# A change to a kernel

A Trainium2 kernel in Tile. Each change is traced through the code before it is run; then its result is given, and at the end why.

## The inputs

From the reference program:

~~~python
D_MODEL = 2048
BATCH = 1
SEQ = 256
DEPTH = 1
DEC_BATCH = 8
DEC_SEQ = 8
PAST_LEN = 2048
PAGE_SIZE = 128
D_MIX = 2 * D_MODEL
GATE_WIDTH = D_MIX // 2
GATE_HEADS = 16
GATE_HEAD_DIM = GATE_WIDTH // GATE_HEADS
CHUNK = 128
SSM_WIDTH = D_MIX - GATE_WIDTH
SSM_HEAD_DIM = 64
SSM_HEADS = SSM_WIDTH // SSM_HEAD_DIM
SSM_GROUPS = 4
SSM_STATE = 128
SSM_CONV = 4
SSM_CHUNK = 128
SSM_CONV_DIM = SSM_WIDTH + 2 * SSM_GROUPS * SSM_STATE
IN_DIM = 2 * GATE_WIDTH + SSM_WIDTH + SSM_CONV_DIM + SSM_HEADS
D_FF = 11 * D_MODEL // 4
FFN_CONV = 3
EPS = 1e-6
kernel_name = "hybrid_chunkmlp_ssd_convffn_step"
_drawn_inputs = setup_inputs
def setup_inputs(seed: int = 0) -> dict:
    key = jax.random.key(seed)
    ks = jax.random.split(key, 32)
    nrm = jax.random.normal
    f32 = jnp.float32
    dt0 = jnp.exp(jax.random.uniform(ks[12], (DEPTH, SSM_HEADS), f32, np.log(1e-3), np.log(1e-1)))
    return {
        "x_prompt": nrm(ks[0], (BATCH, SEQ, D_MODEL), f32),
        "x_sample": nrm(ks[1], (DEC_BATCH, DEC_SEQ, D_MODEL), f32),
        "state_ssm": 0.1 * nrm(ks[2], (DEPTH, DEC_BATCH, SSM_HEADS, SSM_HEAD_DIM, SSM_STATE), f32),
        "state_ssm_conv": nrm(ks[3], (DEPTH, DEC_BATCH, SSM_CONV - 1, SSM_CONV_DIM), f32),
        "state_ffn_conv": nrm(ks[4], (DEPTH, DEC_BATCH, FFN_CONV - 1, 2 * D_FF), f32),
        "norm_mix_pre": 1.0 + 0.1 * nrm(ks[5], (DEPTH, D_MODEL), f32),
        "w_in": nrm(ks[6], (DEPTH, D_MODEL, IN_DIM), f32) * D_MODEL ** -0.5,
        "gate_ln_g": 1.0 + 0.1 * nrm(ks[7], (DEPTH, GATE_WIDTH), f32),
        "gate_ln_b": 0.01 * nrm(ks[8], (DEPTH, GATE_WIDTH), f32),
        "gate_w_s": nrm(ks[9], (DEPTH, GATE_HEADS, CHUNK, CHUNK), f32) * CHUNK ** -0.5,
        "gate_b_s": 1.0 + 0.1 * nrm(ks[10], (DEPTH, GATE_HEADS, CHUNK), f32),
        "ssm_conv_w": nrm(ks[11], (DEPTH, SSM_CONV, SSM_CONV_DIM), f32) * SSM_CONV ** -0.5,
        "ssm_conv_b": 0.01 * nrm(ks[13], (DEPTH, SSM_CONV_DIM), f32),
        "ssm_dt_bias": dt0 + jnp.log(-jnp.expm1(-dt0)),
        "ssm_a_log": jnp.log(jax.random.uniform(ks[14], (DEPTH, SSM_HEADS), f32, 1.0, 16.0)),
        "ssm_d": 1.0 + 0.1 * nrm(ks[15], (DEPTH, SSM_HEADS), f32),
        "ssm_norm_w": 1.0 + 0.1 * nrm(ks[16], (DEPTH, SSM_WIDTH), f32),
        "w_out": nrm(ks[17], (DEPTH, D_MIX, D_MODEL), f32) * D_MIX ** -0.5,
        "norm_mix_post": 1.0 + 0.1 * nrm(ks[18], (DEPTH, D_MODEL), f32),
        "norm_ffn_pre": 1.0 + 0.1 * nrm(ks[19], (DEPTH, D_MODEL), f32),
        "ffn_w_up": nrm(ks[20], (DEPTH, D_MODEL, 2 * D_FF), f32) * D_MODEL ** -0.5,
        "ffn_conv_w": nrm(ks[21], (DEPTH, FFN_CONV, 2 * D_FF), f32) * FFN_CONV ** -0.5,
        "ffn_conv_b": 0.01 * nrm(ks[22], (DEPTH, 2 * D_FF), f32),
        "ffn_w_down": nrm(ks[23], (DEPTH, D_FF, D_MODEL), f32) * D_FF ** -0.5,
        "norm_ffn_post": 1.0 + 0.1 * nrm(ks[24], (DEPTH, D_MODEL), f32),
    }
def setup_inputs(seed=0):
    import zlib
    import numpy as np
    out = dict(_drawn_inputs(seed))
    spreads = {}
    factors = {'gate_ln_b': 5.747, 'ssm_conv_b': 3.861, 'ffn_conv_b': 6.964}
    for name, (base, spread) in spreads.items():
        noise = np.random.default_rng([zlib.crc32(name.encode()), seed]).standard_normal(out[name].shape)
        drawn = base * np.exp(spread * noise) if base else spread * noise
        out[name] = __import__('jax').numpy.asarray(drawn.astype(out[name].dtype))
    for name, factor in factors.items():
        out[name] = (out[name] * factor).astype(out[name].dtype)
    return out
~~~

## The kernel

This version passes the check below. Parts that the changes do not touch are left out, as marked.

~~~python
from contextlib import ExitStack, nullcontext
from itertools import chain, islice, repeat
import concourse.bass as bass
import concourse.tile as tile
from concourse import mybir
from concourse._compat import with_exitstack
from concourse.masks import make_block_diagonal, make_identity, make_lower_triangular, make_upper_triangular
F32 = mybir.dt.float32
F32R = mybir.dt.float32r
I32 = mybir.dt.int32
AF = mybir.ActivationFunctionType
ALU = mybir.AluOpType
PSUM = bass.MemoryType.PSUM
DRAM = bass.MemoryType.DRAM
P = 128
NP = 256
NB, TS = 8, 8
NS = NB * TS
NT = NP + NS
D = 2048
KD = D // P
DFF = 5632
NF = DFF // P
NH = 32
EPS = 1e-6
EARLY = 8
D_COL = 4 * KD + 120 + 8 * NF
U0, V0, Z0, X0, B0, C0, DT0 = 0, 2048, 4096, 6144, 8192, 8704, 9216
# ... lines 29 to 37 left out
):
    nc = tc.nc
    act, dve, pool, pe, sp = nc.scalar, nc.vector, nc.gpsimd, nc.tensor, nc.sync
    w_in, w_out, ffn_w_up, ffn_w_down = w_in[0], w_out[0], ffn_w_up[0], ffn_w_down[0]
    cp = ctx.enter_context(tc.tile_pool(name="cp", bufs=1))
    dr = ctx.enter_context(tc.tile_pool(name="dr", bufs=1, space=DRAM))
    wp = ctx.enter_context(tc.tile_pool(name="wp", bufs=3))
    tp = ctx.enter_context(tc.tile_pool(name="tp", bufs=2))
    mm = ctx.enter_context(tc.tile_pool(name="mm", bufs=4, space=PSUM))
    ms = ctx.enter_context(tc.tile_pool(name="ms", bufs=4, space=PSUM))
    def misc(name):
        return ms.tile([P, 512], F32, tag="ms", name=name)
    ident = cp.tile([P, P], F32, name="ident")
    with tc.high_priority(offset=200000):
        make_identity(nc, ident)
    ones = cp.tile([P, P], F32, name="ones")
    with tc.high_priority(offset=300000):
        dve.memset(ones, 1.0)
        ps = misc("early")
        for _ in range(EARLY):
            pe.matmul(ps[:, :P], ones, ones, start=True, stop=True)
    upper = cp.tile([P, P], F32, name="upper")
    later = cp.tile([P, P], F32, name="later")
    bd2 = cp.tile([P, P], F32, name="bd2")
    bsel = cp.tile([P, 4], F32, name="bsel")
    upper_s = cp.tile([P, NS], F32, name="upper_s")
    cmask = cp.tile([P, NB, 32], F32, name="cmask")
# ... lines 65 to 81 left out
    prm = cp.tile([P, cols.shape[1]], F32, name="prm")
    def col(i):
        return prm[:, i:i + 1]
    def first():
        return tc.high_priority(offset=200000)
    slab_load = []
    first_raw = []
    def slab(src):
        n = src.shape[2]
        with tc.high_priority(offset=100000):
            m = n * src.shape[1]
            raw = first_raw.pop(0) if first_raw else wp.tile([P, 1024], F32, tag="wraw", name="wraw", bufs=3)
            slab_load.append(sp.dma_start(raw[:, :m].rearrange("p (a n) -> p a n", n=n), src).ins)
            hi = wp.tile([P, 1024], F32R, tag="whi", name="whi", bufs=3)
            act.copy(hi[:, :m], raw[:, :m])
            lo = wp.tile([P, 1024], F32R, tag="wlo", name="wlo", bufs=3)
            dve.tensor_tensor(out=lo[:, :m], in0=raw[:, :m], in1=hi[:, :m].bitcast(F32), op=ALU.subtract)
        def block(k, c):
            o = k * n + c * P
            return hi[:, o:o + P], lo[:, o:o + P]
        return block
    def accumulate(ps, w, xhi, xlo, first, last):
        whi, wlo = w
        pe.matmul(ps, whi, xhi, start=first, stop=False)
        pe.matmul(ps, whi, xlo, start=False, stop=False)
        return pe.matmul(ps, wlo, xhi, start=False, stop=last).ins
    def rows_of(w, k0, nk, c0, n):
        return w[k0 * P:(k0 + nk) * P, c0:c0 + n].rearrange("(k p) n -> p k n", p=P)
    hT = [None, None]
    bg = []
    def tick():
        while bg:
            try:
                next(bg[0])
                return
            except StopIteration:
                bg.pop(0)
    def finish(task):
        while task in bg:
            tick()
    def project(w, c0, evac, width=512, spare=False, late=None, quiet=0, ready=None, small=0, after=None, ahead=1, rate=1, more=None, held=None):
        nb = width // P
        ps = [misc(f"ps_{c0}_{j}") if spare else mm.tile([P, 512], F32, tag="mm", name=f"ps_{c0}_{j}") for j in range(nb)]
        if more:
            ps += [misc(f"ps_{c0}_{j}") for j in range(nb, nb + 2)]
        def part(src, k0, nk, js):
            wb = slab(src)
            for c, j in enumerate(js):
                for k in range(nk):
                    kt = k0 + k
                    accumulate(ps[j][:, :NT], wb(k, c), hT[0][:, kt, :], hT[1][:, kt, :], kt == 0, kt == KD - 1)
                if kt == KD - 1 and late is None:
                    evac(j, ps[j])
            if k0 < KD - quiet:
                for _ in range(rate):
                    tick()
        cuts, k0 = [], 0
        if nb == 4:
            while k0 < KD - 4:
                cuts.append((k0, 1 if k0 < small else 2))
                k0 += cuts[-1][1]
        cuts += [(k, 4) for k in range(k0, KD, 4)]
        there = None
        for cut in cuts[:ahead] if ready else []:
            there = ready(*cut)
        for i, (k0, nk) in enumerate(cuts):
            with tc.issue_after(there or after) if there or after and i > 1 else nullcontext():
                if ready and i + ahead < len(cuts):
                    there = ready(*cuts[i + ahead])
                if nk < 4:
                    part(rows_of(w, k0, nk, c0, 512), k0, nk, range(4))
                    if more and k0 % 4 == 2:
                        with tc.issue_after(held[1]):
                            part(rows_of(w, k0 - 2, 4, more, 256), k0 - 2, 4, (4, 5))
                else:
                    for h in range(nb // 2):
                        part(rows_of(w, k0, 4, c0 + 256 * h, 256), k0, 4, (2 * h, 2 * h + 1))
                    if more:
                        part(rows_of(w, k0, 4, more, 256), k0, 4, (4, 5))
        if late is not None:
            late += [(evac, j, p) for j, p in enumerate(ps)]
    acc = None
    pd_last = []
    def chunk_out(w, ck, hi, lo, begins, done=None, rate=1):
        for nb in range(KD):
            if nb % 2 == 0:
                wb = slab(rows_of(w, 4 * ck, 4, P * nb, 256))
            ps = mm.tile([P, 512], F32, tag="mm", name=f"pd_{ck}_{nb}")
# ... lines 170 to 182 left out
    def rsqrt_of(ss, scale, n, rows=P):
        v = tp.tile([P, n], F32, tag=f"rs_v{n}", name="rs_v")[:rows]
        r = tp.tile([P, n], F32, tag=f"rs_r{n}", name="rs_r", bufs=3)[:rows]
        t = tp.tile([P, n], F32, tag=f"rs_t{n}", name="rs_t")[:rows]
        dve.tensor_scalar(out=v, in0=ss, scalar1=scale, scalar2=EPS, op0=ALU.mult, op1=ALU.add)
        dve.tensor_scalar(out=r.bitcast(I32), in0=v.bitcast(I32), scalar1=-0.5, scalar2=float(0x5F3759DF),
                          op0=ALU.mult, op1=ALU.add)
        for _ in range(3):
            dve.scalar_tensor_tensor(out=t, in0=v, scalar=-0.5, in1=r, op0=ALU.mult, op1=ALU.mult)
            dve.tensor_tensor(out=t, in0=t, in1=r, op=ALU.mult)
            ins = dve.scalar_tensor_tensor(out=r, in0=t, scalar=1.5, in1=r, op0=ALU.add, op1=ALU.mult).ins
        rsqrt_ins.append(ins)
        return r
    rsqrt_ins, sums_ins, spread_ins = [], [], []
    def rsqrt_by_root(ps, scale):
        v, w, r, s = (tp.tile([P, 3], F32, tag=f"rq_{n}", name=f"rs_{n}", bufs=1) for n in "vwrs")
        dve.tensor_scalar(out=v, in0=ps, scalar1=scale, scalar2=EPS, op0=ALU.mult, op1=ALU.add)
        act.activation(s, v, AF.Sqrt)
        dve.reciprocal(w, v)
        dve.tensor_tensor(out=r, in0=s, in1=w, op=ALU.mult)
        dve.scalar_tensor_tensor(out=v, in0=s, scalar=-0.5, in1=r, op0=ALU.mult, op1=ALU.mult)
        rsqrt_ins.append(dve.scalar_tensor_tensor(out=r, in0=v, scalar=1.5, in1=r, op0=ALU.add, op1=ALU.mult).ins)
        return r
    def root_table(behind):
        there = tp.tile([P, 1], F32, tag="there", name="root_there", bufs=1)
        with tc.issue_after(behind):
            act.activation(there, ones[:, 0:1], AF.Sqrt)
    def token_sums(sq, ps=None, more=False):
        begins = ps is None
        ps = misc("tsum") if begins else ps
        for c, o in enumerate((0, P, NT - P)):
            ins = pe.matmul(ps[:, c:c + 1], sq[:, o:o + P], ones[:, 0:1], start=begins and c == 0, stop=not more and c == 2).ins
        sums_ins.append(ins)
        return ps if more else ps[:, 0:3]
    def spread(r, out=None):
        ps = misc("spread")
        for c, o in ((2, NT - P), (0, 0), (1, P)):
            spread_ins.append(pe.transpose(ps[:, o:o + P], r[:, c:c + 1].to_broadcast([P, P]), ident).ins)
        if out is not None:
            act.copy(out, ps[:, :NT])
        return ps[:, :NT]
    def add_square(total, x, begins, adder=pool, place=("sq", 2)):
        if begins:
            return act.activation(total, x, AF.Square).ins
        sq = tp.tile([P, NT], F32, tag=place[0], name="sq", bufs=place[1])
        made = act.activation(sq, x, AF.Square).ins
        adder.tensor_tensor(out=total, in0=total, in1=sq, op=ALU.add)
        return made
    def squares_of(total):
        one, held = [], []
        def step(nb):
# ... lines 234 to 238 left out
            with first():
# ... lines 240 to 243 left out
                one.append(tp.tile([P, NT], F32, tag="sq", name="sq", bufs=2))
# ... lines 245 to 250 left out
    dacs_d = dr.tile([NH, NT + NS], F32, name="dacs_d")
    tot_d = dr.tile([NH, NB], F32, name="tot_d")
    xq_d = dr.tile([4, P, 2, 512], F32, name="xq_d")
    bsp_d = dr.tile([P, 2, 512], F32, name="bsp_d")
    tote_d = dr.tile([P, NH, NB], F32, name="tote_d")
    hp = ctx.enter_context(tc.tile_pool(name="hp", bufs=1))
    hT[0] = hp.tile([P, KD, NT], F32R, tag="h_hi", name="h_hi")
    hT[1] = hp.tile([P, KD, NT], F32R, tag="h_lo", name="h_lo")
    r1 = hp.tile([P, NT], F32, name="r1")
    acc = hp.tile([P, KD, NT], F32, name="acc_mix")
    d_col = prm[:, D_COL:D_COL + 16]
    bias_bc = cp.tile([P, NH], F32, name="bias_bc")
    a_bc = cp.tile([P, NH], F32, name="a_bc")
    prm_at = dict(zip(("norm", "sc", "fw0", "fw1", "fw2", "fb"),
                      ((0, KD, 2 * KD, 3 * KD), (4 * KD, 4 * KD + 96), *((4 * KD + 120 + 2 * NF * i,) for i in range(4)))))
    sst = cp.tile([P, 24, NB, 3], F32, name="sst")
    behind_r1 = []
    def params():
        with tc.issue_after(slab_load[-1]):
            sp.dma_start(prm, cols)
            sp.dma_start(sst, sconv)
            sp.dma_start(bias_bc, ssm_dt_bias[0:1, :].broadcast_to([P, NH]))
            sp.dma_start(a_bc, ssm_a_log[0:1, :].broadcast_to([P, NH]))
        there = tp.tile([P, 1], F32, tag="there", name="r1_there", bufs=1)
        behind_r1.append(pool.tensor_copy(there, r1[:, 0:1]).ins)
    def scaled(ps, func, out):
        ev = tp.tile([P, NT], F32, tag="pv", name="ev", bufs=4)
        with first():
            dve.tensor_tensor(out=ev, in0=ps[:, :NT], in1=r1, op=ALU.mult)
        act.activation(out, ev, func)
    def split(hi, lo, x, scale=None):
        if scale is None:
            act.copy(hi, x)
            dve.tensor_tensor(out=lo, in0=x, in1=hi.bitcast(F32), op=ALU.subtract)
        else:
            made = act.activation(hi, x, AF.Copy, scale=scale).ins
            dve.scalar_tensor_tensor(out=lo, in0=x, scalar=scale, in1=hi.bitcast(F32), op0=ALU.mult, op1=ALU.subtract)
            return made
    def out_parts(pool_, name):
        return (pool_.tile([P, 4, NT], F32R, tag=f"{name}hi", name=f"{name}hi"),
                pool_.tile([P, 4, NT], F32R, tag=f"{name}lo", name=f"{name}lo"))
    TOK = ((0, P), (P, P), (NP, NS))
    def by_token(ps, x, c):
        pe.transpose(ps, x[:, P * c:P * c + P], ident)
    def by_head(ap):
        return ap.rearrange("p (h d) -> p h d", d=64)
    def fourfold(out, x):
        for i in range(2):
            act.copy(out[:, :, i], x[:, :, 32 * i:32 * i + 32].unsqueeze(2).to_broadcast([P, 4, 4, 32]))
        return out.rearrange("p k i q t -> p k (i q t)")
    with ExitStack() as mctx:
        op = mctx.enter_context(tc.tile_pool(name="op", bufs=1))
        bT = op.tile([P, 4, NT], F32, name="bT")
        cT = op.tile([P, 4, NT], F32, name="cT")
        pts = op.tile([P, 24, 3], F32, name="pts")
        LP = 347
        def conv_proj(c0, k0, out, soon=0):
            def evac(j, ps):
                with tc.high_priority(offset=soon) if soon else nullcontext():
                    conv(j, ps)
            def conv(j, ps):
                k = k0 + j
                pad = op.tile([P, LP], F32, tag="pad", name="pad", bufs=3)
                tokp = pad[:, 259:347].rearrange("p (b r) -> p b r", r=11)
                with first():
                    pool.memset(pad[:, 0:3], 0.0)
                    pool.tensor_copy(tokp[:, :, 0:3], sst[:, k])
                with first():
                    dve.tensor_tensor(out=pad[:, 3:259], in0=ps[:, :NP], in1=r1[:, :NP], op=ALU.mult)
                    dve.tensor_tensor(out=tokp[:, :, 3:11], in0=ps[:, NP:NT].rearrange("p (b t) -> p b t", b=NB),
                                      in1=r1[:, NP:].rearrange("p (b t) -> p b t", b=NB), op=ALU.mult)
                t = op.tile([P, LP], F32, tag="cv", name="cv", bufs=2)
                n = 344
                act.activation(t[:, :n], pad[:, 0:n], AF.Identity, scale=col(prm_at["sc"][0] + k), bias=col(prm_at["sc"][1] + k))
                for r in range(1, 4):
                    dve.scalar_tensor_tensor(out=t[:, :n], in0=pad[:, r:r + n], scalar=col(prm_at["sc"][0] + 24 * r + k), in1=t[:, :n],
                                             op0=ALU.mult, op1=ALU.add)
                pool.tensor_copy(sst[:, k], tokp[:, :, 8:11])
                pool.tensor_copy(pts[:, k, :], pad[:, 256:259])
                o = out(j)
                act.activation(o[:, :NP], t[:, :NP], AF.Silu)
                act.activation(o[:, NP:NT].rearrange("p (b t) -> p b t", b=NB),
                               t[:, 259:347].rearrange("p (b r) -> p b r", r=11)[:, :, 0:TS], AF.Silu)
            project(w_in, c0, evac, quiet=6)
        def heads_in(g):
            xs = op.tile([P, 4, NT], F32, tag="xs", name="xs", bufs=2)
            conv_proj(X0 + 512 * g, 4 * g, lambda j: xs[:, j, :])
            return xs
        dt = op.tile([P, 5, NH], F32, name="dt")
        nda = op.tile([P, 3, NH], F32, name="nda")
        dec = op.tile([P, 5, NH], F32, name="dec")
        ed = op.tile([P, 4, 4], F32, name="ed")
        def steps():
            ps_dt = mm.tile([P, 512], F32, tag="mm", name="ps_dt")
# ... lines 345 to 349 left out
            dtf = op.tile([P, NT + NS + 2 * P], F32, tag="dtf", name="dtf", bufs=1)
# ... lines 351 to 362 left out
            e = op.tile([P, 5, NH], F32, name="sp_e")
            q = dec
            z2 = tp.tile([P, NT], F32, tag="pv", name="sp_z2", bufs=4)[:, :5 * NH].rearrange("p (c h) -> p c h", c=5)
# ... lines 366 to 403 left out
            dacsT = op.tile([P, NT + NS + 2 * P], F32, tag="dtf", name="dacsT", bufs=1)[:, :NT + NS]
# ... lines 405 to 407 left out
            totc = op.tile([NH, NB], F32, name="totc")
# ... lines 409 to 415 left out
            later_s = tp.tile([P, NT], F32, tag="pv", name="later_s", bufs=4)[:NS, :2 * P].rearrange("p (r q t) -> p r q t", r=2, q=4)
# ... lines 417 to 424 left out
            tote = op.tile([P, NH, NB], F32, name="tote")
# ... lines 426 to 429 left out
        with tc.tile_pool(name="gp", bufs=1) as gp:
            vt = gp.tile([P, 3, D], F32, name="vt")
# ... lines 432 to 435 left out
            wS = gp.tile([P, 4, NB, TS], F32, name="wS")
            pool.memset(wS[NS:], 0.0)
            held = gp.tile([P, 1], F32, name="held")
            with tc.high_priority(offset=300000):
                act.activation(held, ones[:, 0:1], AF.Square)
            x_split = []
            def x_ready(k0, nk):
                with tc.high_priority(offset=100000):
                    cs = slice(KD + NT * k0 if k0 else 0, KD + NT * (k0 + nk))
                    sp.dma_start(flat[:, cs], xT[:, cs])
                    for _ in range({4: 1, 6: 1, 8: 1, 10: 1, 12: 2}.get(k0, 0)):
                        load_by_token()
                    for kt in range(k0, k0 + nk):
                        x = xf[:, kt, :]
                        x_split.append(act.activation(hT[0][:, kt, :], x, AF.Copy, scale=pre[:, kt:kt + 1]).ins)
                        dve.scalar_tensor_tensor(out=hT[1][:, kt, :], in0=x, scalar=pre[:, kt:kt + 1],
                                                 in1=hT[0][:, kt, :].bitcast(F32), op0=ALU.mult, op1=ALU.subtract)
            ssq = gp.tile([P, 3, 2], F32, name="ssq1")
            pool.memset(ssq, 1.0)
            xp = acc.rearrange("p k n -> p (k n)")[:, :2 * D].rearrange("p (c d) -> p c d", c=2)
            by_tok = [(xp[:, c, D // 2 * i:D // 2 * (i + 1)], slice(0, P), slice(P * c, P * c + P), c, i)
                      for c in range(2) for i in range(2)]
            by_tok += [(t.rearrange("p k n -> p (k n)")[64:, :D // 2], slice(64, P), slice(NP, NT), 2, i) for i, t in enumerate((bT, cT))]
            to_load = list(by_tok)
            def load_by_token():
                if to_load:
                    t, _, rows, _, i = to_load.pop(0)
                    sp.dma_start(t, x_tok[rows, D // 2 * i:D // 2 * (i + 1)])
            def x_squares():
                for n, (t, at, _, c, i) in enumerate(by_tok):
                    with tc.high_priority(offset=50000), tc.issue_after(x_split[min(15, 11 + n)]):
                        act.activation(t, t, AF.Square, accum_out=ssq[at, c, i:i + 1])
                with first():
                    ss1 = gp.tile([P, 3], F32, name="ss1")
                    dve.tensor_reduce(out=ss1, in_=ssq, axis=mybir.AxisListType.X, op=ALU.add)
                    return rsqrt_of(ss1, 1.0 / D, 3)
            def turned(g, vf):
                if g == 0:
                    pool.memset(vt[NS:, 2], 0.0)
                for c, (o, n) in enumerate(TOK):
                    ps = misc("vt_ps")
                    for j in range(4):
                        pe.transpose(ps[:n, P * j:P * j + P], vf[:, j, o:o + n], ident)
                    act.copy(vt[:n, c, 512 * g:512 * g + 512], ps[:n])
            vfs = [gp.tile([P, 4, NT], F32, tag="vf", name="vf", bufs=2) for _ in range(2)]
            first_raw += [vf.rearrange("p k n -> p (k n)")[:, 512 * i:512 * i + 512] for vf in vfs for i in range(2)]
            late = []
            project(w_in, V0, lambda j, ps: scaled(ps, AF.Gelu, vfs[0][:, j, :]), ready=x_ready, small=4, ahead=0, late=late)
            with tc.high_priority(offset=100000):
                while to_load:
                    load_by_token()
            def with_r1():
                yield
                yield
                with first():
                    r = x_squares()
                yield
                spread(r, r1)
                params()
                for ev, j, ps in late:
                    ev(j, ps)
            task = with_r1()
            next(task)
            bg.append(task)
            project(w_in, V0 + 512, lambda j, ps: scaled(ps, AF.Gelu, vfs[1][:, j, :]), width=256, spare=True)
            turned(0, vfs[0])
            project(w_in, V0 + 768, lambda j, ps: scaled(ps, AF.Gelu, vfs[1][:, 2 + j, :]), width=256)
            turned(1, vfs[1])
            for g in range(2, 4):
                vf = gp.tile([P, 4, NT], F32, tag="vf", name="vf", bufs=2)
                project(w_in, V0 + 512 * g, lambda j, ps: scaled(ps, AF.Gelu, vf[:, j, :]))
                turned(g, vf)
            def layer_norm():
                mv = gp.tile([P, 3, 2], F32, name="mv")
                pool.memset(mv, 1.0)
                for c, (o, n) in enumerate(TOK):
                    st = gp.tile([P, 4, 6], F32, tag="bn", name="bn", bufs=2)
                    for q in range(4):
                        dve.bn_stats(st[:n, q, :], vt[:n, c, 512 * q:512 * q + 512])
                    dve.bn_aggr(mv[:n, c, :], st[:n].rearrange("p a b -> p (a b)"))
                    yield
                lr = rsqrt_of(mv[:, :, 1], 1.0, 3)
                rows = []
                def load(q):
                    cs = slice(512 * q, 512 * q + 512)
                    for name, src in (("lg", gate_ln_g), ("lb", gate_ln_b)):
                        rows.append(gp.tile([P, 512], F32, tag=name, name=name, bufs=2))
                        with tc.issue_after(behind_r1[0]):
                            pool.dma_start(rows[-1], src[0:1, cs].broadcast_to([P, 512]))
                load(0)
                load(1)
                yield
                for q in range(4):
                    for c, (o, n) in enumerate(TOK):
                        v = vt[:n, c, 512 * q:512 * q + 512]
                        dve.scalar_tensor_tensor(out=v, in0=v, scalar=mv[:n, c, 0:1], in1=rows[2 * q][:n], op0=ALU.subtract, op1=ALU.mult)
                        dve.scalar_tensor_tensor(out=v, in0=v, scalar=lr[:n, c:c + 1], in1=rows[2 * q + 1][:n], op0=ALU.mult, op1=ALU.add)
                        if c == 2 and q < 2:
                            load(q + 2)
                        yield
                act.dma_start(o_v_p[0, 0].rearrange("t h d -> t (h d)"), vt[:, 1, :])
                act.dma_start(o_v_s[0].rearrange("b t h d -> (b t) (h d)"), vt[:NS, 2, :])
            def gate_up(g):
                uf = gp.tile([P, 4, NT], F32, tag="vf", name="uf", bufs=2)
                project(w_in, U0 + 512 * g, lambda j, ps: scaled(ps, AF.Gelu, uf[:, j, :]))
                return uf
            def gate_mix(g, uf, res):
                wT = gp.tile([P, 4, P], F32, tag="wT", name="wT", bufs=1)
                w8 = gp.tile([NS, 4, TS], F32, tag="w8", name="w8", bufs=1)
                bs = gp.tile([P, 4, P], F32, tag="bs", name="bs", bufs=1)
                with tc.issue_after(behind_r1[0]):
# ... lines 547 to 549 left out
                yield
                with tc.issue_after(rsqrt_ins[1]):
                    dve.tensor_tensor(out=wT, in0=wT, in1=upper.unsqueeze(1).to_broadcast([P, 4, P]), op=ALU.mult)
                    for j in range(4):
# ... lines 554 to 558 left out
                for j in range(4):
# ... lines 560 to 564 left out
                    s = tp.tile([P, NT], F32, tag="ev", name="s", bufs=2)
# ... lines 566 to 575 left out
            normed = layer_norm()
            bg.append(normed)
            conv_proj(B0, 16, lambda j: bT[:, j, :], 50000)
            conv_proj(C0, 20, lambda j: cT[:, j, :], 50000)
            tasks = steps()
            next(tasks)
            bg.append(tasks)
            x0 = heads_in(0)
            finish(normed)
# ... lines 585 to 595 left out
        with tc.tile_pool(name="sd", bufs=1) as sd:
            btok = sd.tile([P, 2, 512], F32, name="btok")
            bsp = sd.tile([P, 2, 512], F32R, name="bsp")
            shared = op.tile([P, NT + NS + 2 * P], F32, tag="dtf", name="cb_cms", bufs=1)
# ... lines 600 to 602 left out
            x4 = fourfold(sd.tile([P, 4, 2, 4, 32], F32, tag="x4", name="b4", bufs=1), bT[:, :, NP:NT])
# ... lines 604 to 617 left out
            def ssd(g):
# ... lines 619 to 621 left out
                def load_state(i):
                    st = [sd.tile([P, 512], F32, tag="st", name="st", bufs=8) for _ in range(2)]
                    for h in range(2):
                        sp.dma_start(st[h], state_ssm[4 * h + i, g])
                    return st
                def load_sums(j):
                    cs = sd.tile([P, 2, NT], F32, tag="cs", name="cs", bufs=3)
                    o = NS * (j // 2)
                    sp.dma_start(cs, dacs_d[h0 + 2 * j:h0 + 2 * j + 2, o:o + NT].unsqueeze(0).broadcast_to([P, 2, NT]))
                    return cs
                sts = [load_state(0), load_state(1)]
                xdt = sd.tile([P, 3, 512], F32, tag="xdt", name="xdt", bufs=1)
                def times(out, ps, c, at=slice(0, P), h=slice(0, 8)):
                    n = h.stop - h.start
                    dve.tensor_tensor(out=by_head(out), in0=by_head(ps),
                                      in1=dt[at, c, h0 + h.start:h0 + h.stop].unsqueeze(2).to_broadcast([at.stop - at.start, n, 64]), op=ALU.mult)
                x4 = fourfold(sd.tile([P, 4, 2, 4, 32], F32, tag="x4", name="x4", bufs=1), xs[:, :, NP:NT])
# ... lines 639 to 647 left out
                xq = sd.tile([P, 2, 512], F32, tag="x4", name="xq", bufs=1)
# ... lines 649 to 668 left out
                def decayed(i, c):
                    xde = sd.tile([P, 512], F32, tag="xde", name="xde", bufs=1)
                    pool.tensor_tensor(out=by_head(xde), in0=by_head(xdt[:, c, :]),
                                      in1=dec[:, i, h0:h0 + 8].unsqueeze(2).to_broadcast([P, 8, 64]), op=ALU.mult)
                    return xde
# ... lines 674 to 682 left out
                s1 = sd.tile([P, 512], F32, tag="s1", name="s1", bufs=1)
                act.copy(s1, ps)
                ps_yo = misc("yo_ps")
                def with_c(i, st):
                    for r in range(2):
                        for h in range(2):
                            row = 64 * r + 32 * h
                            pe.matmul(ps_yo[row:row + 32, :256], cms[:, 4 * h + i, :], st[h][:, 256 * r:256 * r + 256],
                                      start=i == 0, stop=i == 3, tile_position=(0, row))
# ... lines 692 to 700 left out
                def places(hl):
                    return ((NS, P), (NS + P, P), (0, NS)) if hl < 4 else ((0, P), (P, P), (NP, NS))
                def decays(hl):
                    j, i = hl // 2, hl % 2
                    at = places(hl)
                    if i == 0:
                        cs = load_sums(j)
                        cpx = sd.tile([P, 2, P], F32, tag="cpx", name="cpx", bufs=2)
# ... lines 709 to 724 left out
                    def both(cols, w, x, **flags):
                        for i, m, _, cpx in pair:
                            hl = 2 * j + i
                            pe.matmul(ps[64 * i:64 * i + 64, cols], w(hl), x(hl, m, cpx), tile_position=(0, 64 * i), **flags)
                    def hs(hl):
                        return slice(64 * hl, 64 * hl + 64)
# ... lines 731 to 748 left out
                def final():
                    ps = misc("fin_ps")
                    made = pe.matmul(ps, btok[:, 1, bs], x1d, start=True, stop=True)
                    yield made.ins
                    dve.tensor_tensor(out=s1, in0=s1, in1=ps, op=ALU.add)
                    (pool if g == 3 else act).dma_start(o_ssm_p[g], s1)
                    yield
# ... lines 756 to 764 left out
            def heads_out(g, rate, later):
                ssq = hp.tile([P, NT], F32, tag="ssq", name="ssq")
                y = x_of.pop(g)
                def z_evac(j, ps):
                    if j == 0:
                        finish(tasks[g])
                    zs = tp.tile([P, NT], F32, tag="ev", name="zs", bufs=2)
                    with first():
                        scaled(ps, AF.Silu, zs)
                        dve.tensor_tensor(out=y[:, j, :], in0=y[:, j, :], in1=zs, op=ALU.mult)
                        add_square(ssq, y[:, j, :], j == 0, dve)
                project(w_in, Z0 + 512 * g, z_evac, quiet=4, rate=rate)
                def norm():
                    yield from repeat(None, later)
                    with first():
                        r = rsqrt_of(token_sums(ssq), 1.0 / 512, 3)
                    yield from repeat(None, later)
                    rb = spread(r)
                    res[g] += [h[:, KD - 4:] for h in hT] if g == 3 else out_parts(hp, "o")
                    for j in range(4):
                        dve.tensor_tensor(out=y[:, j, :], in0=y[:, j, :], in1=rb, op=ALU.mult)
                        split(res[g][0][:, j, :], res[g][1][:, j, :], y[:, j, :], col(prm_at["norm"][3] + 4 * g + j))
# ... lines 787 to 789 left out
            def heads_in_next(g):
                x_of[g] = heads_in(g)
                bg.append(tasks[g])
# ... lines 793 to 808 left out
            sq2 = hp.tile([P, NT], F32, tag="ssq", name="sq2")
# ... lines 810 to 812 left out
            act.dma_start(o_sconv_s, sst)
            def unread(n, behind):
                ps = misc("unread")
                with tc.issue_after(behind):
                    for i in range(n):
                        made = pe.matmul(ps[:, :NT], res[2][0][:, i % 4, :P], res[2][0][:, i % 4, :], start=True, stop=True).ins
                return made
# ... lines 820 to 835 left out
            sq3 = hp.tile([P, NT], F32, tag="ssq", name="sq3")
            xr, added, whole = {}, [], []
            def load_x(q):
                xr[q] = op.tile([P, 4, NT], F32, tag="xs", name="xr", bufs=2)
                sp.dma_start(xr[q], xT[:, KD + 4 * q * NT:KD + (4 * q + 4) * NT].rearrange("p (k n) -> p k n", n=NT))
            def x1_ready(k0, nk):
                for kt in range(k0, k0 + nk):
                    q, k = kt // 4, kt % 4
                    a = acc[:, kt, :]
                    with first() if kt < 2 else tc.high_priority(offset=100000), tc.issue_after(added[0] if kt else behind):
                        dve.scalar_tensor_tensor(out=a, in0=a, scalar=col(prm_at["norm"][0] + kt), in1=r2b, op0=ALU.mult, op1=ALU.mult)
                        added.append(dve.tensor_tensor(out=a, in0=a, in1=xr[q][:, k, :], op=ALU.add).ins)
                        whole.append(split(hT[0][:, kt, :], hT[1][:, kt, :], a, col(prm_at["norm"][1] + kt)))
                        if k == 3 and q < 2:
                            load_x(q + 2)
# ... lines 851 to 858 left out
    with tc.tile_pool(name="fp", bufs=1) as fp:
        r3 = fp.tile([P, NT], F32, name="r3")
        LF = 338
        ptf = fp.tile([P, 2 * NF, 2], F32, name="ptf")
        def ffn_up(g):
            fst = fp.tile([P, 2, 4, NB, 2], F32, tag="fst", name="fst", bufs=2)
# ... lines 865 to 867 left out
            stg = fp.tile([P, 2, 4, NB, 2], F32, tag="stg", name="stg", bufs=2)
            gcv = fp.tile([P, 4, LF], F32, tag="gcv", name="gcv", bufs=2)
            hi = fp.tile([P, 4, NT], F32R, tag="fhi", name="fhi", bufs=2)
            lo = fp.tile([P, 4, NT], F32R, tag="flo", name="flo", bufs=2)
            def evac(half, j, ps):
                k = NF * half + 4 * g + j
                n = 336
                pad = fp.tile([P, LF], F32, tag="pad", name="pad", bufs=5)
                tokp = pad[:, 258:338].rearrange("p (b r) -> p b r", r=10)
                pool.memset(pad[:, 0:2], 0.0)
                pool.tensor_copy(tokp[:, :, 0:2], fst[:, half, j])
                with first():
                    dve.tensor_tensor(out=pad[:, 2:258], in0=ps[:, :NP], in1=r3[:, :NP], op=ALU.mult)
                    dve.tensor_tensor(out=tokp[:, :, 2:10], in0=ps[:, NP:NT].rearrange("p (b t) -> p b t", b=NB),
                                      in1=r3[:, NP:].rearrange("p (b t) -> p b t", b=NB), op=ALU.mult)
                if half == 0:
                    t = gcv[:, j, :]
                else:
                    t = fp.tile([P, LF], F32, tag="ucv", name="ucv", bufs=2)
                act.activation(t[:, :n], pad[:, 0:n], AF.Identity, scale=col(prm_at["fw0"][0] + k), bias=col(prm_at["fb"][0] + k))
                for r in range(1, 3):
                    dve.scalar_tensor_tensor(out=t[:, :n], in0=pad[:, r:r + n], scalar=col(prm_at[f"fw{r}"][0] + k), in1=t[:, :n],
                                             op0=ALU.mult, op1=ALU.add)
                pool.tensor_copy(stg[:, half, j], tokp[:, :, 8:10])
                pool.tensor_copy(ptf[:, k, :], pad[:, 256:258])
                if half == 0:
                    act.activation(t[:, :n], t[:, :n], AF.Gelu_apprx_tanh)
                    return
                gt = gcv[:, j, :]
                a = fp.tile([P, NT], F32, tag="a", name="a", bufs=2)
                dve.tensor_tensor(out=a[:, :NP], in0=t[:, :NP], in1=gt[:, :NP], op=ALU.mult)
                dve.tensor_tensor(out=a[:, NP:].rearrange("p (b t) -> p b t", b=NB),
                                  in0=t[:, 258:338].rearrange("p (b r) -> p b r", r=10)[:, :, 0:TS],
                                  in1=gt[:, 258:338].rearrange("p (b r) -> p b r", r=10)[:, :, 0:TS], op=ALU.mult)
                split(hi[:, j, :], lo[:, j, :], a)
            if g == 0:
# ... lines 904 to 910 left out
                raw = fp.tile([P, NT], F32, name="raw")
# ... lines 912 to 915 left out
                ps = mm.tile([P, 512], F32, tag="mm", name="ps_other")
# ... lines 917 to 934 left out
        sq4 = fp.tile([P, NT], F32, name="sq4")
        squares, one = squares_of(sq4)
        def last(nb):
            a = acc[:, nb, :]
            squares(nb)
            act.activation(a, a, AF.Copy, scale=col(prm_at["norm"][2] + nb))
        def renewals():
            kept = hp.tile([P, 4, NT], F32R, tag="ohi", name="kept").rearrange("p k n -> p (k n)")
            more = hp.tile([P, 4, NT], F32R, tag="olo", name="xsp").rearrange("p k n -> p (k n)")
# ... lines 944 to 948 left out
            def load(g, i):
                st = [fp.tile([P, 512], F32, tag="st", name="st", bufs=4) for _ in range(2)]
                for h in range(2):
                    sp.dma_start(st[h], state_ssm[4 * h + i, g])
                return st
# ... lines 954 to 957 left out
            for g in range(4):
# ... lines 959 to 961 left out
                for h in range(2):
                    raw = fp.tile([P, 512], F32, tag="raw", name="raw", bufs=1)
# ... lines 964 to 990 left out
        NG = NF // 4
# ... lines 992 to 994 left out
        for g in range(NG):
# ... lines 996 to 998 left out
            if g == 0:
                acc = fp.tile([P, KD, NT], F32, name="acc_ffn")
# ... lines 1001 to 1005 left out
        def hand_over(where, *blocks):
            for nb in blocks:
                x1p[nb] = where[0].tile([P, 512], F32, tag=where[1], name="x1p")[:, :NT]
                made = pe.matmul(x1p[nb], ident, x1[:, nb, :], start=True, stop=True)
            return made.ins
        banks, more = (mm, "mm"), (ms, "ms")
# ... lines 1012 to 1022 left out
        with tc.issue_after(made):
            r4 = spread(r)
            r4s = fp.tile([P, NT], F32, name="r4s")
# ... lines 1026 to 1044 left out
_OUTS = [
# ... lines 1046 to 1053 left out
    def blocks(v):
        return v.reshape(-1, P).T
    def states(v, n):
        return v.reshape(v.shape[0], v.shape[1], n, P).transpose(3, 2, 0, 1)
# ... lines 1058 to 1077 left out
def returned(r):
    import numpy as np
    y = r["out_y"].transpose(2, 1, 0).reshape(NT, D)
    def rows(v):
        return np.moveaxis(v, (1, 0), (-2, -1)).reshape(*v.shape[2:], -1)
    def heads(v):
        return v.transpose(0, 1, 3, 2).reshape(1, -1, NH, 64, P)
    out = (y[:NP][None], y[NP:].reshape(NB, TS, D), heads(r["out_ssm_state_prompt"][None]),
           rows(r["out_ssm_conv_prompt"])[None, None], rows(r["out_ffn_conv_prompt"])[None, None],
           r["out_chunk_v_prompt"], heads(r["out_ssm_state_sample"]),
           rows(r["out_ssm_conv_sample"])[None], rows(r["out_ffn_conv_sample"])[None], r["out_chunk_v_sample"])
    return tuple(np.ascontiguousarray(v) for v in out)
def kernel(**inputs):
# ... lines 1091 to 1097 left out
    args = [nc.dram_tensor(name, a.shape, _mybir.dt.from_np(a.dtype), kind="ExternalInput").ap() for name, a in arrays.items()]
    for name, shape in _OUTS:
        args.append(nc.dram_tensor(f"out_{name}", shape, _mybir.dt.float32, kind="ExternalOutput").ap())
# ... lines 1101 to 1105 left out
~~~

## The check

Each version is built for the chip and then run in the instruction-level simulator with its race detector on. The run must end, and the outputs must be finite and agree with the reference within bounds. A version can fail by a data race, a semaphore race, a deadlock, NaN or inf, wrong values, a read of memory that it has not written, or a refusal by the build. The simulator fills memory that was never written with NaN and refuses most reads of bytes that still belong to an earlier tile. Tile gives a tile its slot at its first write; tiles of one tag take their slots in the order in which the code first writes them, while other ready work may be reordered; a deadlock over slots is found when the kernel is built. The race detector takes semaphore waits and drains, with what follows from them, as order. Queue order serves between TensorE's matmuls and transposes, except in the row-tile case below; on another engine it does not order a compute instruction's write after an earlier compute instruction's read, whatever the distance. It also counts as data races, when nothing orders them, two engines on one PSUM bank and 32-partition quadrant, reads included; two matmuls from different row tiles of one tiling mode into one bank and quadrant; and two Pool instructions in which different Q7 cores both read or both write the same 16 partitions, the cores being counted from each operand's start partition. A wait on an engine's compute instruction covers its earlier compute instructions. Most reads of SBUF or PSUM bytes last written under another tensor's name are refused, padding included.

## Change 1, to the kernel above

~~~diff
--- before.py
+++ after.py
@@ -119,9 +119,9 @@
     def finish(task):
         while task in bg:
             tick()
-    def project(w, c0, evac, width=512, spare=False, late=None, quiet=0, ready=None, small=0, after=None, ahead=1, rate=1, more=None, held=None):
+    def project(w, c0, evac, width=512, late=None, quiet=0, ready=None, small=0, after=None, ahead=1, rate=1, more=None, held=None):
         nb = width // P
-        ps = [misc(f"ps_{c0}_{j}") if spare else mm.tile([P, 512], F32, tag="mm", name=f"ps_{c0}_{j}") for j in range(nb)]
+        ps = [mm.tile([P, 512], F32, tag="mm", name=f"ps_{c0}_{j}") for j in range(nb)]
         if more:
             ps += [misc(f"ps_{c0}_{j}") for j in range(nb, nb + 2)]
         def part(src, k0, nk, js):
@@ -141,13 +141,11 @@
                 cuts.append((k0, 1 if k0 < small else 2))
                 k0 += cuts[-1][1]
         cuts += [(k, 4) for k in range(k0, KD, 4)]
-        there = None
-        for cut in cuts[:ahead] if ready else []:
-            there = ready(*cut)
+        to_make = list(cuts) if ready else []
         for i, (k0, nk) in enumerate(cuts):
-            with tc.issue_after(there or after) if there or after and i > 1 else nullcontext():
-                if ready and i + ahead < len(cuts):
-                    there = ready(*cuts[i + ahead])
+            with tc.issue_after(after) if after and i > 1 else nullcontext():
+                while to_make and len(cuts) - len(to_make) <= max(i + ahead, (i + 1) * (i == len(cuts) - 2)):
+                    ready(*to_make.pop(0))
                 if nk < 4:
                     part(rows_of(w, k0, nk, c0, 512), k0, nk, range(4))
                     if more and k0 % 4 == 2:
@@ -264,15 +262,12 @@
     prm_at = dict(zip(("norm", "sc", "fw0", "fw1", "fw2", "fb"),
                       ((0, KD, 2 * KD, 3 * KD), (4 * KD, 4 * KD + 96), *((4 * KD + 120 + 2 * NF * i,) for i in range(4)))))
     sst = cp.tile([P, 24, NB, 3], F32, name="sst")
-    behind_r1 = []
     def params():
         with tc.issue_after(slab_load[-1]):
             sp.dma_start(prm, cols)
             sp.dma_start(sst, sconv)
             sp.dma_start(bias_bc, ssm_dt_bias[0:1, :].broadcast_to([P, NH]))
             sp.dma_start(a_bc, ssm_a_log[0:1, :].broadcast_to([P, NH]))
-        there = tp.tile([P, 1], F32, tag="there", name="r1_there", bufs=1)
-        behind_r1.append(pool.tensor_copy(there, r1[:, 0:1]).ins)
     def scaled(ps, func, out):
         ev = tp.tile([P, NT], F32, tag="pv", name="ev", bufs=4)
         with first():
@@ -310,7 +305,7 @@
                     conv(j, ps)
             def conv(j, ps):
                 k = k0 + j
-                pad = op.tile([P, LP], F32, tag="pad", name="pad", bufs=3)
+                pad = spare_pads.pop(0) if spare_pads and j % 2 else op.tile([P, LP], F32, tag="pad", name="pad", bufs=3)
                 tokp = pad[:, 259:347].rearrange("p (b r) -> p b r", r=11)
                 with first():
                     pool.memset(pad[:, 0:3], 0.0)
@@ -438,37 +433,25 @@
             held = gp.tile([P, 1], F32, name="held")
             with tc.high_priority(offset=300000):
                 act.activation(held, ones[:, 0:1], AF.Square)
-            x_split = []
+            x_asked = []
+            x_sq = []
+            def x_load(k0, nk):
+                cs = slice(KD + NT * k0 if k0 else 0, KD + NT * (k0 + nk))
+                sp.dma_start(flat[:, cs], xT[:, cs])
             def x_ready(k0, nk):
                 with tc.high_priority(offset=100000):
-                    cs = slice(KD + NT * k0 if k0 else 0, KD + NT * (k0 + nk))
-                    sp.dma_start(flat[:, cs], xT[:, cs])
-                    for _ in range({4: 1, 6: 1, 8: 1, 10: 1, 12: 2}.get(k0, 0)):
-                        load_by_token()
+                    for at in {0: (0,), 1: (1,), 2: (2,), 3: (3,), 4: (4, 6), 6: (8, 10), 8: (12, 14)}.get(k0, ()):
+                        x_load(at, 1 if at < 4 else 2)
                     for kt in range(k0, k0 + nk):
                         x = xf[:, kt, :]
-                        x_split.append(act.activation(hT[0][:, kt, :], x, AF.Copy, scale=pre[:, kt:kt + 1]).ins)
+                        act.activation(hT[0][:, kt, :], x, AF.Copy, scale=pre[:, kt:kt + 1])
                         dve.scalar_tensor_tensor(out=hT[1][:, kt, :], in0=x, scalar=pre[:, kt:kt + 1],
                                                  in1=hT[0][:, kt, :].bitcast(F32), op0=ALU.mult, op1=ALU.subtract)
-            ssq = gp.tile([P, 3, 2], F32, name="ssq1")
-            pool.memset(ssq, 1.0)
-            xp = acc.rearrange("p k n -> p (k n)")[:, :2 * D].rearrange("p (c d) -> p c d", c=2)
-            by_tok = [(xp[:, c, D // 2 * i:D // 2 * (i + 1)], slice(0, P), slice(P * c, P * c + P), c, i)
-                      for c in range(2) for i in range(2)]
-            by_tok += [(t.rearrange("p k n -> p (k n)")[64:, :D // 2], slice(64, P), slice(NP, NT), 2, i) for i, t in enumerate((bT, cT))]
-            to_load = list(by_tok)
-            def load_by_token():
-                if to_load:
-                    t, _, rows, _, i = to_load.pop(0)
-                    sp.dma_start(t, x_tok[rows, D // 2 * i:D // 2 * (i + 1)])
-            def x_squares():
-                for n, (t, at, _, c, i) in enumerate(by_tok):
-                    with tc.high_priority(offset=50000), tc.issue_after(x_split[min(15, 11 + n)]):
-                        act.activation(t, t, AF.Square, accum_out=ssq[at, c, i:i + 1])
-                with first():
-                    ss1 = gp.tile([P, 3], F32, name="ss1")
-                    dve.tensor_reduce(out=ss1, in_=ssq, axis=mybir.AxisListType.X, op=ALU.add)
-                    return rsqrt_of(ss1, 1.0 / D, 3)
+                with tc.high_priority(offset=50000):
+                    for kt in range(k0 - k0 % 2, k0 + nk - 1, 2):
+                        act.activation(acc[:, kt:kt + 2, :], xf[:, kt:kt + 2, :], AF.Square)
+                        if kt:
+                            dve.tensor_tensor(out=acc[:, 0:2, :], in0=acc[:, 0:2, :], in1=acc[:, kt:kt + 2, :], op=ALU.add)
             def turned(g, vf):
                 if g == 0:
                     pool.memset(vt[NS:, 2], 0.0)
@@ -479,32 +462,36 @@
                     act.copy(vt[:n, c, 512 * g:512 * g + 512], ps[:n])
             vfs = [gp.tile([P, 4, NT], F32, tag="vf", name="vf", bufs=2) for _ in range(2)]
             first_raw += [vf.rearrange("p k n -> p (k n)")[:, 512 * i:512 * i + 512] for vf in vfs for i in range(2)]
-            late = []
-            project(w_in, V0, lambda j, ps: scaled(ps, AF.Gelu, vfs[0][:, j, :]), ready=x_ready, small=4, ahead=0, late=late)
-            with tc.high_priority(offset=100000):
-                while to_load:
-                    load_by_token()
             def with_r1():
-                yield
-                yield
+                yield from repeat(None, 7)
                 with first():
-                    r = x_squares()
+                    dve.tensor_tensor(out=acc[:, 0, :], in0=acc[:, 0, :], in1=acc[:, 1, :], op=ALU.add)
+                    r = rsqrt_of(token_sums(acc[:, 0, :]), 1.0 / D, 3)
                 yield
                 spread(r, r1)
                 params()
-                for ev, j, ps in late:
-                    ev(j, ps)
-            task = with_r1()
-            next(task)
-            bg.append(task)
-            project(w_in, V0 + 512, lambda j, ps: scaled(ps, AF.Gelu, vfs[1][:, j, :]), width=256, spare=True)
+            after_v = []
+            def behind(x):
+                there = tp.tile([P, 1], F32, tag="there", name="v_there", bufs=1)
+                after_v.append(pool.tensor_copy(there, x).ins)
+            r1_task = with_r1()
+            bg.append(r1_task)
+            def v_pass(g, vf, **more):
+                project(w_in, V0 + 512 * g, lambda j, ps: scaled(ps, AF.Gelu, vf[:, j, :]), **more)
+            v_pass(0, vfs[0], ready=x_ready, small=4, ahead=0)
+            v_pass(1, vfs[1])
             turned(0, vfs[0])
-            project(w_in, V0 + 768, lambda j, ps: scaled(ps, AF.Gelu, vfs[1][:, 2 + j, :]), width=256)
-            turned(1, vfs[1])
             for g in range(2, 4):
                 vf = gp.tile([P, 4, NT], F32, tag="vf", name="vf", bufs=2)
-                project(w_in, V0 + 512 * g, lambda j, ps: scaled(ps, AF.Gelu, vf[:, j, :]))
-                turned(g, vf)
+                v_pass(g, vf)
+                turned(g - 1, vfs[-1])
+                vfs.append(vf)
+                if g == 2:
+                    behind(vf[:, 3, 0:1])
+            def last_turned():
+                yield
+                turned(3, vfs[-1])
+            bg.append(last_turned())
             def layer_norm():
                 mv = gp.tile([P, 3, 2], F32, name="mv")
                 pool.memset(mv, 1.0)
@@ -520,7 +507,7 @@
                     cs = slice(512 * q, 512 * q + 512)
                     for name, src in (("lg", gate_ln_g), ("lb", gate_ln_b)):
                         rows.append(gp.tile([P, 512], F32, tag=name, name=name, bufs=2))
-                        with tc.issue_after(behind_r1[0]):
+                        with tc.issue_after(after_v[0]):
                             pool.dma_start(rows[-1], src[0:1, cs].broadcast_to([P, 512]))
                 load(0)
                 load(1)
@@ -543,7 +530,7 @@
                 wT = gp.tile([P, 4, P], F32, tag="wT", name="wT", bufs=1)
                 w8 = gp.tile([NS, 4, TS], F32, tag="w8", name="w8", bufs=1)
                 bs = gp.tile([P, 4, P], F32, tag="bs", name="bs", bufs=1)
-                with tc.issue_after(behind_r1[0]):
+                with tc.issue_after(after_v[-1]):
                     pool.dma_start(wT, gate_wT[:, 4 * g:4 * g + 4, :])
                     pool.dma_start(w8, gate_w8[:, 4 * g:4 * g + 4, :])
                     pool.dma_start(bs, gate_b_s[0:1, 4 * g:4 * g + 4, :].broadcast_to([P, 4, P]))
@@ -573,9 +560,12 @@
                     split(hi[:, j, :], lo[:, j, :], s)
                     if j % 2:
                         yield
+            spare_pads = op.tile([P, 4, NT], F32, tag="xs", name="xs_pads", bufs=2).rearrange("p k n -> p (k n)")
+            spare_pads = [spare_pads[:, LP * i:LP * i + LP] for i in range(3)]
             normed = layer_norm()
             bg.append(normed)
             conv_proj(B0, 16, lambda j: bT[:, j, :], 50000)
+            behind(bT[:, 0, 0:1])
             conv_proj(C0, 20, lambda j: cT[:, j, :], 50000)
             tasks = steps()
             next(tasks)
~~~

### Trace

1. Hunks in order.
- `project` loses `spare`; its four accumulators always come from tag "mm" (4 banks).
- The `ready` calls move to a `to_make` queue, and their `issue_after(there)` goes.
- `params` loses `behind_r1` and the pool copy of `r1`.
- `conv` may take `pad` from `spare_pads`.
- `x_ready` loads x ahead and squares it into `acc`; the by-token loads, `ssq`, `x_squares` and `x_split` go.
- `with_r1` now waits seven yields, sums `acc[:, 0, :]`, and no longer runs the `late` list; V pass 0 no longer passes `late`.
- V pass 1 becomes one 512-wide pass, each `turned` comes later, and `last_turned` becomes a background task.
- `after_v[0]` and `after_v[-1]` replace `behind_r1[0]` in `layer_norm` and `gate_mix`.
- `spare_pads` is one "xs" tile cut in three.

2. The cuts of V pass 0: nb = 4, small = 4, KD = 16. The loop gives (0,1), (1,1), (2,1), (3,1), (4,2), (6,2), (8,2), (10,2), then (12,4), nine in all. With ahead = 0 the test is `made <= max(i, (i + 1) * (i == 7))`. At i = 0 one call is made; at i = 4 the call for (4,2); at i = 7 made goes 7 then 8, so both (10,2) and (12,4) are called; at i = 8 nothing is left. Each cut's `hT` is traced before its matmuls.

3. Are all x columns loaded before use? k0 = 0..3 load one tile each; k0 = 4 loads 4 and 6; k0 = 6 loads 8 and 10; k0 = 8 loads 12 and 14. Calls for 10 and 12 load nothing and find theirs already traced. `x_load(0, 1)` starts at column 0, so `pre` comes too. The last slice ends at KD + 16·NT. That covers everything.

4. Are the squares complete? k0 = 0: `range(0, 0, 2)` is empty. k0 = 1: `range(0, 1, 2)` gives 0, which writes `acc[:, 0:2]`. k0 = 3 gives 2, k0 = 4 gives 4, and k0 = 12 gives 12 and 14. Every pair is squared once and added to pair 0. `acc` is SBUF float32, written by ScalarE before VectorE reads it. All of this is traced by i = 7, before that cut's part.

5. Now the timing of `with_r1`, whose ticks are run by `part`:
`if kt == KD - 1 and late is None: evac(j, ps[j])` comes first, and `if k0 < KD - quiet: for _ in range(rate): tick()` comes after the loop over j. quiet = 0 and rate = 1, so each part ticks once, at its end. `bg` holds only `r1_task`, and no `next(...)` is made on it beforehand.
- Parts i = 0..6 (k0 = 0, 1, 2, 3, 4, 6, 8): ticks 1 to 7 stop at the seven items of `repeat(None, 7)`.
- Part i = 7 (k0 = 10): tick 8 resumes, adds the two blocks of pair 0 of `acc`, runs `token_sums` and `rsqrt_of`, and stops at the bare `yield`.
- Cut i = 8 has nk = 4 and thus two parts. Part h = 0, js = (0, 1), reaches kt = 15 and evacuates j = 0 and then j = 1 before its tick. Only then does tick 9 run `spread(r, r1)`.

6. What do those evacuations read? The lambda calls `scaled(ps, AF.Gelu, vf[:, j, :])`, whose first line is `dve.tensor_tensor(out=ev, in0=ps[:, :NP+NS], in1=r1, ...)` in effect (`ps[:, :NT]`). So `r1` is an operand of two VectorE multiplies traced before `act.copy(out, ps[:, :NT])` with out = `r1`. Is `r1` written elsewhere earlier? `r1 = hp.tile([P, NT], F32, name="r1")` is a fresh tile in a bufs = 1 pool, and the printed lines contain no other writer. In the old code the `late` list held all four evacuations, and `with_r1` ran them after `spread(r, r1)`; that holding back went with the hunk.

7. Could something still finish the task first? `r1_task` is a name used only in `bg.append(r1_task)`; no printed line calls `finish(r1_task)`. `slab` has left-out surroundings, but its printed body does not tick, and `evac` in `v_pass` is the bare lambda. Could the scheduler move the write ahead? Dependencies follow the traced order: the read comes first, so the copy into `r1` is a write after those reads and must follow them. `with first()` on the multiply only makes it earlier. No schedule gives these two reads the value of `r1`. Evacuations j = 2, 3 come in part h = 1, after tick 9, and read it properly.

8. The remaining places. `spare_pads`: 3·347 = 1041 of 1280 columns. They are popped at B0 j = 1, B0 j = 3 and C0 j = 1; afterwards the list is empty and tag "pad" serves. Each slice has columns 0:3, 3:259 and 259:347 written before `pad[:, r:r + 344]` is read, under its own tile's name. The tile takes one of two "xs" slots, `heads_in(0)` takes the other, and the pad readers finish without needing a later "xs" tile.

9. PSUM: pass 0 holds four "mm" banks; pass 1 needs them after the Gelu multiplies, which wait for no later bank. `token_sums` and `spread` use "ms". `turned(0, vfs[0])` after pass 1 and `turned(g - 1, vfs[-1])` read the previous pass's tile, and at g = 2 that is `vfs[1]`. The vf tile of g = 2 reuses the slot of `vfs[0]`, whose transposes were traced after pass 1 and before it.

10. `last_turned` sits ahead of `normed` in `bg`, so its second tick in B0 writes `vt` group 3 before `bn_stats`. `after_v[0]` is filled at g = 2, before any `load`. `behind` copies SBUF to SBUF on the Pool engine, which is legal there.

11. Weighing: squares, loads, pads and banks close. The finding of steps 5 to 7 is certain on every schedule: two multiplies take `r1` before any instruction has written it, and a tile gets its slot only at its first write. The forecast is a refused read of never-written memory; a complaint already in the build, or NaN in the V tile, is the next most likely face of the same fault.

Verdict before the run: it reads memory that it has not written, or goes out of bounds (chance of passing: 4 in 100).

### Result

The version read memory that it had not written, or went out of bounds.

~~~text
RuntimeError: Attempt to read data for sbuf tensor r1_105 (id: 17) accessed memory that's uninitialized
~~~

## Trying a fix

Step 5 of the trace found this fault and step 7 closed it: `r1_105` in the message is the tile `r1`, read by the Gelu multiplies of j = 0 and j = 1 before tick 9 traces its write. The repair has to hold those evacuations back until `spread(r, r1)` is traced, while the sums keep their gap.

~~~diff
--- before.py
+++ after.py
@@ -479,5 +479,8 @@
             def v_pass(g, vf, **more):
                 project(w_in, V0 + 512 * g, lambda j, ps: scaled(ps, AF.Gelu, vf[:, j, :]), **more)
-            v_pass(0, vfs[0], ready=x_ready, small=4, ahead=0)
+            late = []
+            v_pass(0, vfs[0], ready=x_ready, small=4, ahead=0, late=late)
+            for ev, j, bank in late:
+                ev(j, bank)
             v_pass(1, vfs[1])
             turned(0, vfs[0])
~~~

With a list in `late`, `part` evacuates nothing; tick 9, in cut 8, writes `r1` and the four evacuations follow `project`. They precede pass 1, so the four "mm" banks come free, while `token_sums` and `spread` need only "ms" banks. No new tile or space is taken. The remaining risk is a second fault in the new pads, the later turns, or left-out lines around `vt`; the printed lines show none. Chance of passing: 87 in 100.

The patched version passed the check.

The run confirms that the write of `r1` is now traced before its first read, and the check finds no second fault; the patched version was not run on a chip. The patch cures the fault. It gives up part of the change: pass 0 has a `late` list again, so evacuations 0 and 1 are traced after the second half's matmuls. Dropping the bare `yield` in `with_r1` is another place, untested.

## Why change 1 failed

The simulator's rule decides, as its message shows: the bytes that a VectorE multiply reads must be written before they are read. Tile keeps the traced order of a read and a later write, so no schedule could help. Before the change, all four evacuations waited in `late`, and `with_r1` ran them after `spread(r, r1)`. A chip would be harmed too, as the code shows: two blocks of V would be multiplied by leftover bytes.

The trace in hindsight. Step 5 decided it, by placing tick 9 after evacuations j = 0 and 1; steps 6 and 7 followed the read to `r1` and set aside another writer and a rescue by the scheduler. These three steps hold.

The result settles step 11's alternatives: the report is an uninitialized read, neither a build complaint nor NaN. Step 3 rested in part on left-out lines, since `flat`, `xf` and `pre` are defined there; the deciding steps used printed lines. The places closed in steps 8 to 10 stand unchanged in the patched version, which passed.

To carry over. When a background task writes an operand, count the task's yields against the ticks and check that the writing tick is traced before the first read of that operand, not merely within the same pass. A list that held the readers back, once dropped, leaves only that count to order them.
